# A change to a kernel

A Trainium2 kernel in Tile. Each change is traced through the code before it is run; then its result is given, and at the end why.

## The inputs

From the reference program:

~~~python
D_MODEL = 1024
BATCH = 1
SEQ = 512
DEPTH = 1
DEC_BATCH = 8
DEC_SEQ = 4
PAST_LEN = 4096
PAGE_SIZE = 128
N_RET_HEADS = 4
RET_HEAD_DIM = 256
D_RET = N_RET_HEADS * RET_HEAD_DIM
CHUNK = 128
D_CONV = D_MODEL
CONV_WIDTH = 31
N_MEM = 256
N_XA_HEADS = 4
XA_HEAD_DIM = 256
D_XA = N_XA_HEADS * XA_HEAD_DIM
N_BRANCH = 3
D_FF = 4 * D_MODEL
ROPE_BASE = 10000.0
EPS = 1e-6
D_IN = 4 * D_RET + 2 * D_CONV + D_XA + N_BRANCH * D_MODEL
SPLITS = (D_RET, 2 * D_RET, 3 * D_RET, 4 * D_RET, 4 * D_RET + 2 * D_CONV, 4 * D_RET + 2 * D_CONV + D_XA)
kernel_name = "gated_retention_conformer_memory_decoder_step"
_first_inputs = setup_inputs
_narrow_inputs = setup_inputs
~~~

The reference program's inputs, by name, type and shape:

~~~text
x_prompt: float32 [1, 512, 1024]
x_sample: float32 [8, 4, 1024]
mem_prompt: float32 [1, 256, 1024]
state_ret: float32 [1, 8, 4, 256, 256]
state_conv: float32 [1, 8, 30, 1024]
cache_mem_k: float32 [1, 8, 256, 4, 256]
cache_mem_v: float32 [1, 8, 256, 4, 256]
g_mix: float32 [1, 1024]
w_in: float32 [1, 1024, 10240]
ret_gn_g: float32 [1, 1024]
conv_w: float32 [1, 31, 1024]
conv_b: float32 [1, 1024]
conv_ln_g: float32 [1, 1024]
conv_ln_b: float32 [1, 1024]
w_conv_out: float32 [1, 1024, 1024]
w_out: float32 [1, 1024, 1024]
g_ffn: float32 [1, 1024]
w_up: float32 [1, 1024, 4096]
w_down: float32 [1, 4096, 1024]
g_mem: float32 [1, 1024]
w_mem_kv: float32 [1, 1024, 2048]
g_final: float32 [1024]
~~~

## The kernel

This version passes the check below. Parts that the changes do not touch are left out, as marked.

~~~python
from contextlib import ExitStack
import numpy as np
import concourse.bacc as bacc
import concourse.bass as bass
import concourse.tile as tile
from concourse import mybir
from concourse.bass_utils import run_bass_kernel_spmd
from concourse.masks import make_identity
F32 = mybir.dt.float32
F32R = mybir.dt.float32r
AF = mybir.ActivationFunctionType
ALU = mybir.AluOpType
# ... lines 13 to 57 left out
class Builder:
    def __init__(self, ctx, tc, a, o):
# ... lines 60 to 67 left out
        self.later = []
# ... lines 69 to 76 left out
        self.phase = self.tc.tile_pool(name="ffn", bufs=1, reuse_waits="tile")
# ... lines 78 to 111 left out
    def run(self, jobs, end=None):
        def lazy(j):
            g = j()
            if g is not None:
                yield from g
        gens = [lazy(j) for j in jobs]
        while gens:
            for g in list(gens):
                try:
                    next(g)
                except StopIteration:
                    gens.remove(g)
            if len(gens) == 1 and end is not None and self.taps and self.dve_ns < end and self.quota > 0:
                self.tap()
    def mm3(self, out, wh, wl, xh, xl, start, stop):
        mm = self.nc.tensor.matmul
        mm(out, wh, xh, start=start, stop=False)
        mm(out, wh, xl, start=False, stop=False)
        mm(out, wl, xh, start=False, stop=stop)
    def vec(self, n, j):
        return self.vecs[:, VEC[n] + j: VEC[n] + j + 1]
    def post(self, t, fn, ns=0, banks=1):
        self.posts.setdefault(t, []).append((fn, ns, banks))
    @staticmethod
    def two(ap):
        return ap.rearrange("p (a b) -> p a b", a=2)
    def load(self, t):
        if t >= len(self.chunks) or "parts" in self.chunks[t] or "products" in self.chunks[t]:
            return
        w, idx = self.chunks[t]["w"]
        ks = self.chunks[t]["ks"]
        if w == "w_mv":
            src = self.a[w][(idx - 8) // 4][:, 2 * (idx % 4):2 * (idx % 4) + 2].rearrange("p s (k c) -> p s k c", k=4)
        else:
            src = self.a[w][idx].rearrange("p (s k) c -> p s k c", s=2)
        if self.second:
            self.loaded[t] = []
            for k in ks:
                raw = self.mx.tile([P, 4, P], F32, name=self.name("raw"), tag="rawh", bufs=4)
                self.nc.sync.dma_start(out=raw, in_=src[:, k])
                self.loaded[t].append(raw)
            return
        if w == "w_out":
            if idx == 0:
                self.wraw = self.big("wraw", [P, 4, 2, 4, P])
            raw = self.wraw[:, idx]
        elif w in ("w_mem_kv", "w_mv") and idx % 6 > 1:
            if idx % 2 == 0:
                self.pair = self.mx.tile([P, 2, 2, 4, P], F32, name=self.name("raws"), tag="S8", bufs=2)
            raw = self.pair[:, idx % 2]
        else:
            raw = self.mx.tile([P, 2, 4, P], F32, name=self.name("raw"), tag="raw", bufs=2)
        self.nc.sync.dma_start(out=raw[:, :len(ks)], in_=src[:, ks[0]:ks[-1] + 1])
        self.loaded[t] = [raw[:, i] for i in range(len(ks))]
    def prep(self, t):
        if t >= len(self.chunks) or t not in self.loaded:
            return
        parts = []
        raws = self.loaded.pop(t)
        for raw in raws:
            hi = self.sb.tile([P, 4, P], F32R, name=self.name("whi"), tag="whi", bufs=4)
            lo = self.sb.tile([P, 4, P], F32R, name=self.name("wlo"), tag="wlo", bufs=4)
            self.nc.scalar.copy(hi, raw)
            parts.append((hi, lo))
        self.chunks[t]["parts"] = lambda: parts
        for raw, (hi, lo) in zip(raws, parts):
            yield
            self.tt(lo, raw, hi, ALU.subtract)
    def pe_cost(self, t):
        c = self.chunks[t]
        return len(c["hs"]) * len(c["ks"]) * 12 * (115 if c["n"] > 256 else 109)
    def up_rhs(self, h, k, s):
        return self.hs[k % 4][:, h, 2 * (k // 4) + s]
    def group_rhs(self, g):
        a = self.ag[g]
        return lambda h, k, s: a[:, h, k, s * HALF:(s + 1) * HALF]
    def pair_step(self, t):
        c = self.chunks[t]
        mm = self.nc.tensor.matmul
# ... lines 191 to 196 stand in the diff
                    mm(out, w[:, i], xs[i][:, h, SLOT[n]], start=(start and i == 0 and w is wh and h == 0),
                       stop=(i == 3 and w is wl), skip_group_check=True)
        s12, s3 = self.tmp("s12"), self.tmp("s3", HALF)
        s1, s2 = s12[:, :HALF], s12[:, HALF:]
        put = c["put"]
        product("m1", p, True)
        self.nc.scalar.copy(s1, p)
        self.units(1)
        product("m6", q, True)
        self.tt(s2, q, s1, ALU.add)
        self.units(1)
        product("m5", r, True)
        self.units(1)
        self.run([lambda: self.prep(t + 2), lambda: self.prep(t + 3)])
        self.load_to(t + 6)
        self.units(1)
        product("m7", q, False)
        self.tt(s3, q, s1, ALU.add)
        put(3, r, s3)
        self.units(1)
        product("m2", p, False)
        put(0, p, None)
        self.units(1)
        product("m4", q, False)
        put(2, q, s1)
        low = c["evac"](1)
        self.units(1)
        product("m3", r, False)
        put(1, r, s2)
        low()
        self.later.append(c["evac"](0))
        self.run([f() for f, _, _ in self.posts.pop(t, [])])
        self.pe_ns += 10500
        self.dve_ns = max(self.dve_ns, self.pe_ns)
    def load_to(self, t):
        while self.loads <= t:
            self.load(self.loads)
            self.loads += 1
    def units(self, n):
        for _ in range(n):
            next(self.wgen, None)
    def quarter(self, u, i):
        if u < 16:
            t = self.mx.tile([P, 4, P], F32, name=self.name("rq"), tag="rq%d" % i, bufs=1)
            src = self.a["w_up"][2 * u + i // 2].rearrange("p (s k) c -> p s k c", s=2)[:, i % 2]
        else:
            t = self.mx.tile([P, 4, P], F32, name=self.name("rq"), tag="rq%d" % (i % 4), bufs=1)
            src = self.a["w_last"][i % 4, i // 4]
        self.nc.sync.dma_start(out=t, in_=src)
        self.rq[(u, i)] = t
    def high(self, src):
        hi = self.mx.tile([P, 4, P], F32R, name=self.name("sh"), tag="sh", bufs=8)
        lo = self.mx.tile([P, 4, P], F32R, name=self.name("sl"), tag="sl", bufs=8)
        self.nc.scalar.copy(hi, src)
        return src, hi, lo
    def low(self, s):
        src, hi, lo = s
# ... lines 254 to 260 stand in the diff
            m1 = self.high(a11)
            self.tt(s3, a11, a21, ALU.subtract)
            yield
            self.tt(s2, a22, s3, ALU.subtract)
            yield
            m6 = self.high(s2)
            w["m1"] = self.low(m1)
            self.quarter(u + 1, 0)
            yield
            self.tt(a21, a21, a22, ALU.add)
            yield
            m5 = self.high(a21)
            w["m6"] = self.low(m6)
            yield
            m7 = self.high(s3)
            w["m5"] = self.low(m5)
            self.quarter(u + 1, 2)
            yield
            m2 = self.high(a12)
            w["m7"] = self.low(m7)
            yield
            m4 = self.high(a22)
            w["m2"] = self.low(m2)
            yield
            self.tt(a12, a12, s2, ALU.subtract)
            yield
            m3 = self.high(a12)
            w["m4"] = self.low(m4)
            self.quarter(u + 1, 3)
            yield
            w["m3"] = self.low(m3)
            self.quarter(u + 1, 1)
            yield
        held = []
        for h, x in ((0, None), (2, None), (None, 0), (3, None), (None, 1), (1, None), (None, 2), (None, 3),
                     (4, None), (5, None), (6, None), (7, None)):
            if h is None:
                self.scale_back(x)()
            else:
                held.append((h, self.high(self.rq[(16, h)])))
                if len(held) > 1:
                    self.residue(*held.pop(0))
            yield
        self.residue(*held.pop(0))
        yield
    def residue(self, i, r):
        self.res[i] = self.low(r)
        if i < 4:
            self.quarter(16, 4 + i)
    def step(self, t):
        c = self.chunks[t]
        if "products" in c:
            return self.pair_step(t)
        self.quota = c.get("quota", 99)
        pt = self.mv_step(t) if "mv" in c else c["last"]() if "last" in c else self.dense(c)
        self.pe_ns += self.pe_cost(t)
        self.dve_ns = max(self.dve_ns, self.pe_ns)
        self.after(t, c, pt)
    def dense(self, c):
        mm = self.nc.tensor.matmul
        pt = self.ps.tile([P, 2, 512], F32, name=self.name("pp"), tag="pp", bufs=2)
        parts = c["parts"]()
        n, nk = c["n"], 4 * len(c["ks"])
        x = c["rhs"]()
        if isinstance(x, tuple):
            x = lambda h, k, s, x=x: x[h][:, k, s * n:(s + 1) * n]
        for k in range(nk):
            w = [parts[k // 4][i][:, k % 4] for i in range(2)]
            for i, h in ((0, 0), (0, 1), (1, 0)):
                for s in c["hs"]:
                    mm(pt[:, s, :n], w[i], x(h, k, s), start=(k == 0 and i == h),
                       stop=(k == nk - 1 and i == 1))
        return pt
    def after(self, t, c, pt):
# ... lines 335 to 340 left out
        self.run([lambda: self.prep(t + 2)])
        if c.get("ffn"):
            self.load_to(t + 6)
        self.units(c.get("units", 0))
        later, self.later = self.later, []
        self.run(later)
        jobs = [lambda: c["evac"](pt)]
        if c.get("late"):
            self.run([f() for f, _, _ in posts])
            posts = []
        tails, banks = [], 0
        for f, _, nb in posts:
            if banks + nb > 4:
                self.run(jobs + tails, end)
# ... lines 355 to 359 left out
        if sum(ns for _, ns, _ in posts) > 1500:
            self.run(jobs, end)
            self.run(tails, end)
        else:
            self.run(jobs + tails, end)
# ... lines 365 to 367 left out
        while self.taps and self.dve_ns < end and self.quota > 0:
            self.tap()
    def flush(self, c):
        while self.taps and self.taps[0][0] <= c:
            self.taps.pop(0)[1]()
    def evac_mem(self, j):
        def f(pt):
            t = self.tmp("mkv", NM)
            self.nc.scalar.copy(t, pt[:, 0, :NM])
            self.post(self.index[("mem", j)] + 5, lambda: self.mk_scale(j, t))
# ... lines 378 to 706 left out
    def ret_scores(self, h):
# ... lines 708 to 714 left out
        def tail():
            self.sc = self.big("sc", [P, 2, SC_W], F32R)
            for pair in ((0, 1), (2, 3)):
                ts = []
                for jb in pair:
# ... lines 720 to 765 left out
            self.on = self.mx.tile([P, 4, 256], F32, name=self.name("on"), tag="P5")
# ... lines 767 to 816 left out
    def ret_upd(self, h, w, gs):
        b = {g: self.bank("up") for g in gs}
# ... lines 819 to 848 left out
        self.flush(49)
        b = self.mean_of(self.ysum)
        def tail():
            mean = self.tmp("mean")
            for s in range(2):
                self.nc.scalar.copy(mean[:, s * HALF:(s + 1) * HALF], b[s][:, :HALF])
            self.vsum = self.mx.tile([P, T], F32, name="vsum", tag="ysum")
            sqs = {}
            def sub(c):
                self.tt(self.y[:, c], self.y[:, c], mean, ALU.subtract)
                sqs[c] = self.vsum if c == 0 else self.tmp("sq")
                self.act(sqs[c], self.y[:, c], AF.Square)
            def add(c):
                self.tt(self.vsum, self.vsum, sqs[c], ALU.add)
            self.pipeline(50, NC8, [(0, sub), (2, lambda c: add(c) if c else None)])
        return tail
    def ln_var(self):
        self.flush(50)
        b = self.mean_of(self.vsum)
        def tail():
            r = self.tmp("lnr")
            for s in range(2):
                self.act(r[:, s * HALF:(s + 1) * HALF], b[s][:, :HALF], AF.Sqrt, bias=self.epsc)
            self.v("reciprocal", r, r)
            self.yh = self.big("yh", [P, NC8, T], F32R)
            self.yl = self.big("yl", [P, NC8, T], F32R)
            zs = {}
            def scale(c):
                self.stt(self.y[:, c], self.y[:, c], self.vec("ln_g", c), r, ALU.mult, ALU.mult)
                zs[c] = self.tmp("zs")
                self.act(zs[c], self.y[:, c], AF.Sigmoid, bias=self.vec("ln_b", c))
            def silu(c):
                z = self.y[:, c]
                self.stt(z, z, self.vec("ln_b", c), zs[c], ALU.add, ALU.mult)
                self.nc.scalar.copy(self.yh[:, c], z)
            def low(c):
                self.tt(self.yl[:, c], self.y[:, c], self.yh[:, c], ALU.subtract)
            self.pipeline(51, NC8, [(0, scale), (1, silu), (2, low)])
        return tail
    def conv_rhs(self):
        self.flush(51)
        return self.yh, self.yl
    def evac_conv_out(self, j):
        def f(pt):
            if j == 0:
                self.mh = self.big("mh", [P, NC8, T], F32R)
                self.ml = self.big("ml", [P, NC8, T], F32R)
            t = self.tmp("co")
            self.tt(self.two(t), pt[:, :, :HALF], self.two(self.g1[:, j]), ALU.mult)
            self.tt(t, t, self.m[:, j], ALU.add)
            yield from self.split(self.mh[:, j], self.ml[:, j], t)
        return f
    def evac_out(self, j):
        def f(pt):
            i, par = j // 2, j % 2
            if j == 0:
                self.x1 = self.big("x1", [P, NC8, T])
                self.ssq = self.mx.tile([P, T], F32, name="ssq", tag="ssq")
            if par == 0:
                self.hs.append(self.big("hs", [P, 2, 8, HALF], F32R))
                self.z = self.mx.tile([P, 4, HALF], F32, name=self.name("z"), tag="Z", bufs=2)
            h = self.hs[i][:, :, 2 * par:2 * par + 2]
            x = self.two(self.x1[:, j])
            self.tt(x, pt[:, :, :HALF], self.two(self.xin[j]), ALU.add)
            gf = self.vec("g_ffn", j)
            self.act(h[:, 0], x, AF.Copy, scale=gf)
            sq = self.ssq if j == 0 else self.tmp("sq")
            self.act(sq, self.x1[:, j], AF.Square)
            self.act(self.z[:, 2 * par:2 * par + 2], x, AF.Copy, scale=gf)
            yield
            self.stt(h[:, 1], x, gf, h[:, 0], ALU.mult, ALU.subtract)
# ... lines 920 to 926 stand in the diff
            self.tt(z[:, 1], z[:, 0], z[:, 1], ALU.subtract)
            self.tt(z[:, 0], z[:, 2], z[:, 0], ALU.subtract)
            self.tt(z[:, 2], z[:, 2], z[:, 1], ALU.subtract)
            self.tt(z[:, 3], z[:, 3], z[:, 2], ALU.subtract)
            yield
            yield from self.split(self.hs[i][:, 0, 4:], self.hs[i][:, 1, 4:], z)
        return tail
    def ffn_scale(self):
        b = self.mean_of(self.ssq)
        def tail():
            self.v2 = self.tmp("v2")
            for s in range(2):
                self.act(self.v2[:, s * HALF:(s + 1) * HALF], b[s][:, :HALF], AF.Identity, bias=self.epsc)
            self.rs2 = self.mx.tile([P, T], F32, name="rs2", tag="rs2")
            self.nc.scalar.copy(self.rs2, self.v2)
            self.act(self.mx.tile([P, 1], F32, name="warm", tag="warm"), self.epsc, AF.Sqrt)
        return tail
    def scale_x(self, j):
        def tail():
            self.tt(self.x1[:, j], self.x1[:, j], self.v2, ALU.mult)
        return tail
    def invert(self, i):
        def tail():
            r = self.rs2[:, 68 * i:68 * i + 68]
            self.v("reciprocal", r, r)
        return tail
    def act_tile(self, g):
        if g not in self.ag:
            self.ag[g] = self.big("a", [P, 2, 4, T], F32R)
        return self.ag[g]
    def evac_up(self, k):
        def f(pt):
            a = self.act_tile(0)
            r = self.tmp("r")
            self.act(self.two(r), pt[:, :, :HALF], AF.Relu)
            self.act(r, r, AF.Square)
            yield from self.split(a[:, 0, k], a[:, 1, k], r)
        return f
    def put_pair(self, u):
        def put(i, src, add):
            if i == 3:
                self.z = self.mx.tile([P, 4, HALF], F32, name=self.name("z"), tag="Z", bufs=2)
            d = self.z[:, ORDER[i]]
            if add is None:
                self.act(d, src, AF.Relu)
            else:
                self.tt(d, src, add, ALU.add)
        return put
    def evac_pair(self, u):
        def f(par):
            z, a = self.z[:, 2 * par:2 * par + 2], self.act_tile(u // 2)
            k = 2 * (u % 2) + par
            self.act(z if par else z[:, 0], z if par else z[:, 0], AF.Relu)
            self.act(z, z, AF.Square)
            def high():
                self.nc.scalar.copy(self.two(a[:, 0, k]), z)
            def low():
                self.tt(self.two(a[:, 1, k]), z, self.two(a[:, 0, k]), ALU.subtract)
            def scaled():
                self.tt(z, z, self.two(self.rs2), ALU.mult)
                high()
                self.later.append(low)
            if u > 13:
                return scaled
            high()
            return low
        return f
    def scale_back(self, j):
        def tail():
            self.tt(self.x1[:, j], self.x1[:, j], self.rs2, ALU.mult)
        return tail
    def evac_down(self, g, j):
        def f(pt):
            x = self.two(self.x1[:, j])
            self.tt(x, pt[:, :, :HALF], x, ALU.add)
        return f
    def last_step(self, j):
        pt = self.ps.tile([P, 2, 512], F32, name=self.name("pp"), tag="pp", bufs=2)
        a = self.ag[7]
        for k in range(4):
            wh, wl = [w[:, j % 4] for w in self.res[4 * (j // 4) + k]]
            self.mm3(pt[:, 0, :FIRST], wh, wl, a[:, 0, k, :FIRST], a[:, 1, k, :FIRST], k == 0, k == 3)
        return pt
    def evac_last(self, j):
        def f(pt):
            x = self.x1[:, j, :FIRST]
            if j > 1:
                self.tt(self.fsq, self.fsq, self.fsq7, ALU.add)
            self.tt(x, pt[:, 0, :FIRST], x, ALU.add)
            sq = self.tmp("sq", FIRST) if j else self.mx.tile([P, FIRST], F32, name="fsq", tag="ssq")
            self.act(sq, x, AF.Square)
            if j == 0:
                self.fsq = sq
            self.fsq7 = sq
        return f
    def residual(self, b):
        banks = [self.bank("xr") for _ in range(2)]
        for r in range(2):
            o = FIRST + r * P
            for j in range(4):
                self.nc.tensor.transpose(banks[r][:, j * P:(j + 1) * P], self.x1[:, 4 * b + j, o:o + P], self.ident)
        def tail():
            if b == 0:
                self.xr = self.big("xr", [P, 2, D])
                self.yr = self.big("yr", [P, 2, D])
                self.gf = self.big("gf", [P, D])
                self.nc.sync.dma_start(out=self.gf, in_=self.a["g_row"])
                self.acc = self.mx.tile([P, 8], F32, name="acc", tag="warm")
            for r in range(2):
                self.nc.scalar.copy(self.xr[:, r, 512 * b:512 * b + 512], banks[r])
        return tail
    def tok_step(self, r, b):
        pt = self.bank("tok")
        a, o = self.ag[7], FIRST + r * P
        for k in range(4):
            wh, wl = [self.wide(w) for w in self.res[4 * b + k]]
            xh, xl = [a[:, h, k, o:o + P] for h in range(2)]
            self.mm3(pt, xh, xl, wh, wl, k == 0, k == 3)
            if r == b == 0 and k == 1:
                self.fin = self.final()
        return pt
    def evac_tok(self, r, b):
        def f(pt):
            sl = slice(512 * b, 512 * b + 512)
            x, y, g = self.xr[:, r, sl], self.yr[:, r, sl], self.gf[:, sl]
            acc = self.acc[:, 4 * r:4 * r + 4]
            if r == b == 0:
                self.fin()
            self.tt(x, pt, x, ALU.add)
            self.act(self.tmp("sqd", 512), x, AF.Square, accum_out=acc[:, b:b + 1])
            if b == 0:
                self.tt(y, x, g, ALU.mult)
                yield
                self.v("tensor_scalar", acc[:, 2:3], acc[:, 0:1], 1.0 / D, EPS, op0=ALU.mult, op1=ALU.add)
                return
            self.act(acc[:, 3:4], acc[:, 1:2], AF.Sqrt, scale=1.0 / D, bias=acc[:, 2:3])
            if r:
                for j in range(5, 7):
                    self.item(j)
            yield
            yield
            self.v("reciprocal", acc[:, 3:4], acc[:, 3:4])
            self.act(self.yr[:, r, :512], self.yr[:, r, :512], AF.Copy, scale=acc[:, 3:4])
            self.stt(y, x, acc[:, 3:4], g, ALU.mult, ALU.mult)
            self.nc.scalar.dma_start(out=self.o["yr"][r][:, :512], in_=self.yr[:, r, :512])
            self.nc.sync.dma_start(out=self.o["yr"][r][:, 512:], in_=y)
            if r:
                self.item(7)
        return f
    def final(self):
        b = self.bank("fin")
        self.nc.tensor.matmul(b[:, :FIRST], self.ones, self.fsq, start=True, stop=False)
        self.nc.tensor.matmul(b[:, :FIRST], self.ones, self.fsq7, start=False, stop=True)
        def tail():
            self.fr = self.tmp("fr", FIRST)
            self.act(self.fr, b[:, :FIRST], AF.Sqrt, bias=self.epsc)
            self.v("reciprocal", self.fr, self.fr)
        return tail
    def item(self, j):
        x = self.x1[:, j, :FIRST]
        self.stt(x, x, self.vec("g_final", j), self.fr, ALU.mult, ALU.mult)
        if j % 2:
            self.nc.sync.dma_start(out=self.o["y"][:, j - 1:j + 1], in_=self.x1[:, j - 1:j + 1, :FIRST])
    def outs(self, js):
        def tail():
            for j in js:
                self.item(j)
                yield
        return tail
    def store(self, dst, src):
        self.post_now_store.append((dst, src))
    def cur(self, key):
        return self.index[key]
    def build(self):
        nc = self.nc
        self.post_now_store = []
        self.s8, self.vf, self.w = {}, {}, {}
        self.vecs = self.const("vecs", [P, NVEC])
        nc.scalar.dma_start(out=self.vecs[:, :64], in_=self.a["vecs"][:, :64])
        memt = [self.mx.tile([P, 2, NM], F32, name=self.name("memt"), tag="memt", bufs=4) for _ in range(4)]
        base = [("mem", j) for j in range(8)] + [("mv", b, i) for b in range(2) for i in range(4)]
        mix = [("qx", 0, 0), ("qx", 0, 1), ("qx", 1, 0), ("qx", 1, 1), ("qx", 2, 0), ("qx", 2, 1), ("g2", 0), ("g2", 1),
               ("qx", 3, 0), ("qx", 3, 1)] + [("g2", j) for j in range(2, 8)]
        for h in range(NH):
            for n in ("k", "q", "v"):
                mix += [(n, h, 0), (n, h, 1)]
            for c in range(2):
                mix += [("g", h, c), ("g0", h, c)]
        seq = list(base)
        glu = 0
        for i, k in enumerate(mix):
            while glu < 8 and GLU_AT[glu] == i:
                seq += [("a", glu), ("gt", glu)]
# ... lines 1120 to 1126 stand in the diff
        self.index = {k: i for i, k in enumerate(seq)}
        ix = self.index
        hx = lambda: (self.hh, self.hl)
        self.chunks = []
        for k in seq:
            n = k[0]
            d = dict(ahead=4, hs=(0, 1), ks=(0, 1), n=HALF, rhs=hx)
            if n == "mem":
                d.update(w=("w_mem_kv", k[1]), ahead=6, hs=(0,), n=NM, rhs=lambda: (self.memh, self.meml),
                         evac=self.evac_mem(k[1]))
            elif n == "mv":
                d.update(w=("w_mv", 8 + 4 * k[1] + k[2]), ahead=6, hs=(0,), n=NM, mv=k[1:], evac=self.evac_mv(*k[1:]))
            elif n == "qx":
                d.update(w=("w_in", 48 + 2 * k[1] + k[2]), evac=self.evac_qx(k[1], k[2]))
            elif n == "g2":
                d.update(w=("w_in", 72 + k[1]), evac=self.evac_gate2(k[1]))
            elif n == "a":
                d.update(w=("w_in", 32 + k[1]), evac=self.evac_a(k[1]))
            elif n == "gt":
                d.update(w=("w_in", 40 + k[1]), evac=self.evac_gt(k[1]))
            elif n in ("k", "q"):
                d.update(w=("w_in", (8 if n == "k" else 0) + 2 * k[1] + k[2]), evac=self.evac_rope(n, k[1], k[2]))
            elif n == "v":
                d.update(w=("w_in", 16 + 2 * k[1] + k[2]), evac=self.evac_v(k[1], k[2]))
            elif n == "g":
                d.update(w=("w_in", 24 + 2 * k[1] + k[2]), evac=self.evac_g(k[2]))
            elif n == "g0":
                d.update(w=("w_in", 56 + 2 * k[1] + k[2]), evac=self.evac_gate0(k[2]))
            elif n == "g1":
                d.update(w=("w_in", 64 + k[1]), evac=self.evac_gate1(k[1]))
            elif n == "co":
                d.update(w=("w_conv_out", k[1]), rhs=self.conv_rhs, evac=self.evac_conv_out(k[1]))
            elif n == "wo":
                d.update(w=("w_out", k[1]), rhs=lambda: (self.mh, self.ml), evac=self.evac_out(k[1]),
# ... lines 1161 to 1174 stand in the diff
                d.update(ks=(1,), last=lambda r=k[1], b=k[2]: self.tok_step(r, b), parts=None,
                         evac=self.evac_tok(k[1], k[2]))
            if n in ("up", "pair", "dn", "last", "tok"):
                d.update(ffn=True, ahead=4 if n == "up" else 0)
            self.chunks.append(d)
        first = [self.mx.tile([P, 4, P], F32, name=self.name("raw"), tag="raw0", bufs=2) for _ in range(2)]
        w0 = self.a["w_mem_kv"][0].rearrange("p (s k) c -> p s k c", s=2)
        for s in range(4):
            nc.sync.dma_start(out=memt[s], in_=self.a["memT"][:, 2 * s:2 * s + 2])
            if s < 2:
                nc.sync.dma_start(out=first[s], in_=w0[:, s])
        self.loaded[0] = first
        self.load(1)
        self.cc = self.const("cc", [P, NCC])
        nc.scalar.dma_start(out=self.cc, in_=self.a["cc"])
        nc.scalar.dma_start(out=self.vecs[:, 64:], in_=self.a["vecs"][:, 64:])
        xt = self.big("xt", [P, 4, D])
        xs = self.mx.tile([TS, D], F32, name="xs", tag="P5")
        def x_load(i):
            if i < 4:
                nc.sync.dma_start(out=xt[:, i], in_=self.a["xp"][i * P:(i + 1) * P])
            else:
                nc.sync.dma_start(out=xs, in_=self.a["xs"])
        self.epsc = self.const("epsc", [P, 1])
        nc.vector.memset(self.epsc, EPS)
        self.ident = self.const("ident", [P, P])
        make_identity(nc, self.ident)
        self.ones = self.const("ones", [P, P])
        nc.vector.memset(self.ones, 1.0 / D)
        self.qsp = self.const("qsp", [P, 2, 2, P])
        self.vst = self.const("vst", [P, 256], F32R)
        self.pm = self.mx.tile([P, 2, 2, P], F32, name="pm", tag="pk")
        self.qall = self.const("qall", [P, 2, P])
        for t in (self.qsp, self.pm, self.qall):
            nc.gpsimd.memset(t, 0.0)
        rstd = self.mx.tile([P, 7], F32, name="rstd", tag="rstd")
        nc.vector.memset(rstd, 1.0)
        dump = self.tmp("dump", 1)
        self.act(dump, self.epsc, AF.Sqrt)
        def square(x, i):
            p = x.shape[0]
            self.act(self.mx.tile([P, D], F32, name=self.name("sqd"), tag="ext", bufs=2)[:p], x, AF.Square,
                     accum_out=rstd[:p, i:i + 1])
        def normalise(xs, i):
            r = rstd[:, i:i + len(xs)]
            self.act(r, r, AF.Sqrt, scale=1.0 / D, bias=self.epsc)
            yield
            self.v("reciprocal", r, r)
            for n, x in enumerate(xs):
                yield
                if n:
                    self.v("tensor_scalar", x, x, r[:x.shape[0], n:n + 1], None, op0=ALU.mult)
                else:
                    self.act(x, x, AF.Copy, scale=r[:, n:n + 1])
        memhl = self.big("memhl", [P, 2, NC8, NM], F32R)
        self.memh, self.meml = memhl[:, 0], memhl[:, 1]
        mb = self.bank("warm")
        for _ in range(WARM):
            nc.tensor.matmul(mb[:, :P], self.ones, self.ones, start=True, stop=True)
        def mem_split(k):
            gm, src = self.vec("g_mem", k), memt[k // 2][:, k % 2]
            self.act(self.memh[:, k], src, AF.Copy, scale=gm)
            yield
            self.stt(self.meml[:, k], src, gm, self.memh[:, k], ALU.mult, ALU.subtract)
        def weight(i):
            hi = self.sb.tile([P, 4, P], F32R, name=self.name("whi"), tag="whi", bufs=4)
            lo = self.sb.tile([P, 4, P], F32R, name=self.name("wlo"), tag="wlo", bufs=4)
            parts0.append((hi, lo))
            yield from self.split(hi, lo, first[i])
        def mem_square(i):
            def tail():
# ... lines 1246 to 1257 left out
        for i in range(2):
            self.run([lambda: weight(i)] + [lambda k=k: mem_split(k) for k in range(4 * i, 4 * i + 4)])
        self.loaded.pop(0)
        self.chunks[0]["parts"] = lambda: parts0
        self.run([lambda: self.prep(1)])
        for i in range(2):
            self.post(1 + i, lambda i=i: mem_square(i))
        self.post(4, self.mem_rms, 900)
# ... lines 1266 to 1279 left out
                gm = self.vec("g_mix", k)
                self.act(self.hh[:, k, :SEQ], b, AF.Copy, scale=gm)
                yield
                self.stt(self.hl[:, k, :SEQ], b, gm, self.hh[:, k, :SEQ], ALU.mult, ALU.subtract)
            return tail
        def xs_transpose():
            b = self.bank("xst")
            for k in range(NC8):
                nc.tensor.transpose(b[:, k * TS:(k + 1) * TS], xs[:, k * P:(k + 1) * P], self.ident[:TS, :TS])
            def tail():
                g = self.vecs[:, VEC["g_mix"]:VEC["g_mix"] + 8].unsqueeze(2).to_broadcast([P, NC8, TS])
                t = self.tmp("xsg", NC8 * TS).rearrange("p (k t) -> p k t", k=NC8)
                self.tt(t, b[:, :NC8 * TS].rearrange("p (k t) -> p k t", k=NC8), g, ALU.mult)
                yield from self.split(self.hh[:, :, SEQ:], self.hl[:, :, SEQ:], t)
            return tail
        for i in range(5):
            self.post((0, 1, 3, 4, 5)[i], lambda i=i: (lambda: x_load(i)))
            self.post((3, 4, 5, 6, 7)[i], lambda i=i: (lambda: x_square(i)))
        self.post(5, lambda: (lambda: normalise([xt[:, 0], xt[:, 1]], 2)))
        self.post(8, lambda: (lambda: normalise([xt[:, 2], xt[:, 3], xs], 4)))
        for k in range(NC8):
            self.post((10, 11, 12, 12, 13, 13, 14, 15)[k], lambda k=k: x_transpose(k), 450)
        self.post(10, xs_transpose, 250)
        def consts():
            def tail():
                self.m = self.big("m", [P, NC8, T])
                self.y = self.big("y", [P, NC8, T])
                for w in range(2):
                    self.load_s8(self.a["cmk"][0, w], ("k", w))
                self.cs = self.const("cossin", [P, 2, T])
                nc.sync.dma_start(out=self.cs, in_=self.a["cs"])
            return tail
        self.post(ix[("mv", 1, 3)], consts)
        def at(key, d, fn, *args):
            self.post(ix[key] + d, lambda: fn(*args), *PE_NS.get(fn.__name__, (0, 0)))
        for h in range(NH):
            at(("qx", h, 1), 1, self.xa1, h)
            at(("qx", h, 1), 3, self.xa2, h)
            at(("qx", h, 1), 4, self.xa3, h)
            at(("qx", h, 1), 5, self.xa4, h)
            assert ix[("g2", 2 * h)] > ix[("qx", h, 1)] + 5
            if h < 3:
                assert ix[("qx", h + 1, 1)] + 1 > ix[("qx", h, 1)] + 4
        def dec_load(h):
            def tail():
                self.dec = self.mx.tile([P, SEQ + P + TS], F32, name=self.name("dec"), tag="dec")
                nc.sync.dma_start(out=self.dec, in_=self.a["dec"][h])
            return tail
        for h in range(NH):
            at(("k", h, 0), 0, dec_load, h)
            at(("k", h, 1), 3, self.ret_k, h)
            at(("q", h, 1), 2, self.ret_scores, h)
            at(("v", h, 1), 1, self.ret_intra_s, h)
            at(("v", h, 1), 2, self.ret_v, h)
            at(("v", h, 1), 3, self.ret_o, h)
            at(("g0", h, 1), 0, self.ret_state, h)
            at(("g0", h, 1), 1, self.ret_back, h)
            for i in range(4):
                k, d = (("g0", h, 1), (2, 3, 4, 4)[i]) if h < 3 else (("co", 0), UPD3 + i)
                at(k, d, self.ret_upd, h, i // 2, (2 * (i % 2), 2 * (i % 2) + 1))
            if h < 3:
                for w in range(2):
                    at(("g0", h, 1), 5 + 2 * w, self.load_s8, self.a["st"][h + 1, w], ("s", w))
        at(("g", 3, 0), 0, self.ln_mean)
        at(("g1", 1), 0, self.ln_var)
        for b in range(2):
            at(("last", 3 + 2 * b), 0, self.residual, b)
        at(("tok", 0, 1), 0, lambda: self.outs(range(3)))
        at(("tok", 1, 0), 0, lambda: self.outs(range(3, 5)))
        self.xin = {}
        def xin_load(j):
            def tail():
# ... lines 1352 to 1365 stand in the diff
            at(("dn", 3, i), 0, self.invert, i)
            if i > 3:
                at(("dn", 6, 4 + i // 2), 0, self.scale_back, i)
        pending = []
        for t in range(len(self.chunks)):
            if t == ix[("wo", 0)]:
                self.second_phase()
                for j in range(2):
                    xin_load(j)()
            self.step(t)
            for dst, src in pending:
                nc.sync.dma_start(out=dst, in_=src)
            pending = self.post_now_store
            self.post_now_store = []
        self.flush(99)
        self.phase.__exit__(None, None, None)
def _constants():
    f = np.float32
    inv = np.power(10000.0, -np.arange(0, 256, 2, dtype=f).astype(np.float64) / 256).astype(f)
    pos = np.concatenate([np.arange(SEQ), np.tile(4096 + np.arange(NS), NB)]).astype(f)
    ang = (pos[None, :] * inv[:, None]).astype(np.float64)
    cs = np.stack([np.cos(ang), np.sin(ang)], axis=1).astype(f)
    gam = 1.0 - np.exp2(-5.0 - np.arange(NH, dtype=np.float64))
    j = np.arange(P)
    diff = np.arange(SEQ)[None, :] - j[:, None]
    dec = np.where(diff >= 0, gam[:, None, None] ** np.maximum(diff, 0)[None], 0.0) * SCALE
    s = np.arange(P)
    ok, b, i = (s % 32) < 8, 2 * (s // 32) + (s % 32) // 4, s % 4
    b2, part = s // 16, (s % 16) // 4
    same = (part < 2)[:, None] & ok[None, :] & (b2[:, None] == b[None, :]) & (i[:, None] <= i[None, :])
    msk = np.where(same[None], gam[:, None, None] ** (-(i[None, :, None] + 1.0)), 0.0) * SCALE
    kds = gam[:, None, None] ** (3.0 - np.tile(np.arange(NS), NB)[None, None, :]) * SCALE + np.zeros((1, P, 1))
    cc = np.zeros((P, NCC))
    for h in range(NH):
        for blk in range(4):
            cc[:, C_KDEC + 4 * h + blk] = gam[h] ** (511 - (P * blk + j)) * SCALE
        cc[:, C_GQ + h] = gam[h] ** (i + 1.0)
        for w in range(2):
            cc[:, C_PAR + w] = (b2 % 2 == w) & (part < 3)
        cc[:, C_G4 + h] = gam[h] ** 4
    return cs, np.concatenate([dec, msk, kds], axis=2).astype(f), cc.astype(f)
def _tiles(w):
    k, n = w.shape
    return w.reshape(k // D, NC8, P, n // P, P).transpose(0, 3, 2, 1, 4).reshape(-1, P, NC8, P)
def _rows(x):
    return x.reshape(x.shape[0], NC8, P).transpose(2, 1, 0)
def kernel(**inputs):
    f = {k: np.asarray(v) for k, v in inputs.items()}
    cs, dec, cc = _constants()
    xs = np.concatenate([f["x_prompt"][0], f["x_sample"].reshape(TS, D)], axis=0)
    cols = [f[n].reshape(NC8, P).T for n in
            ("g_mix", "ret_gn_g", "conv_b", "conv_ln_g", "conv_ln_b", "g_ffn", "g_mem", "g_final")]
    cols.append(f["conv_w"][0].reshape(CW, NC8, P).transpose(2, 1, 0).reshape(P, NC8 * CW))
    sconv = np.zeros((P, NC8, NB, XS), np.float32)
    sconv[:, :, :, :EXT] = f["state_conv"][0].reshape(NB, EXT, NC8, P).transpose(3, 2, 0, 1)
    ck = f["cache_mem_k"][0].reshape(4, 2, NM, NH, 2, P).transpose(3, 1, 5, 0, 4, 2)
    cv = f["cache_mem_v"][0].reshape(4, 2, 2, P, NH, 256).transpose(4, 1, 3, 0, 2, 5)
    st = f["state_ret"][0].reshape(4, 2, NH, 2, P, 256).transpose(2, 1, 4, 0, 3, 5)
    ins = {
        "xT": _rows(xs), "xp": f["x_prompt"][0], "xs": f["x_sample"].reshape(TS, D), "memT": _rows(f["mem_prompt"][0]),
        "vecs": np.concatenate(cols, axis=1),
        "cs": cs, "dec": dec, "cc": cc,
        "sconv": sconv.reshape(P, NC8, NB * XS), "cmk": ck, "cmv": cv, "st": st,
        "w_mem_kv": _tiles(f["w_mem_kv"][0][:, :D]),
        "w_mv": f["w_mem_kv"][0][:, D:].reshape(NC8, P, 2, 512).transpose(2, 1, 0, 3), "w_in": _tiles(f["w_in"][0]),
        "w_conv_out": _tiles(f["w_conv_out"][0]), "w_out": _tiles(f["w_out"][0]),
        "w_up": _tiles(f["w_up"][0])[:, :, [0, 2, 4, 6, 1, 3, 5, 7]], "w_down": _tiles(f["w_down"][0]),
        "w_last": f["w_down"][0][-512:].reshape(4, P, 2, 4, P).transpose(0, 2, 1, 3, 4),
        "g_row": np.broadcast_to(f["g_final"], (P, D)),
    }
    ins = {k: np.ascontiguousarray(v) for k, v in ins.items()}
    outs = {"y": (P, NC8, FIRST), "yr": (2, P, D), "mkv": (8, P, NM), "mv": (2, 2, P, 512), "stp": (NH, P, 512), "sts": (NH, 2, P, 4, 2, 256),
# ... lines 1438 to 1458 left out
~~~

## The check

Each version is built for the chip and then run in the instruction-level simulator with its race detector on. The run must end, and the outputs must be finite and agree with the reference within bounds. A version can fail by a data race, a semaphore race, a deadlock, NaN or inf, wrong values, a read of memory that it has not written, or a refusal by the build. The simulator fills memory that was never written with NaN and refuses most reads of bytes that still belong to an earlier tile. Tile gives a tile its slot at its first write; tiles of one tag take their slots in the order in which the code first writes them, while other ready work may be reordered; a deadlock over slots is found when the kernel is built.

## Change 1, to the kernel above

~~~diff
--- before.py
+++ after.py
@@ -191,6 +191,8 @@
         p, q, r = [self.bank(n)[:, :HALF] for n in "pqr"]
         wts, xs = c["products"](), c["slots"]()
         def product(n, out, start):
+            while n not in wts:
+                self.units(1)
             wh, wl = wts[n]
             for i in range(4):
                 for w, h in ((wh, 0), (wh, 1), (wl, 0)):
@@ -254,7 +256,7 @@
         self.tt(lo, src, hi, ALU.subtract)
         return hi, lo
     def weights(self):
-        for u in range(2, 16):
+        for u in range(1, 16):
             a11, a12, a21, a22 = [self.rq[(u, i)] for i in range(4)]
             s3, s2 = [self.mx.tile([P, 4, P], F32, name=self.name("s"), tag="ss", bufs=2) for _ in range(2)]
             w = self.wp[u] = {}
@@ -920,7 +922,7 @@
             if j:
                 self.tt(self.ssq, self.ssq, sq, ALU.add)
             if par:
-                self.post(self.index[("wo", j + 1) if j < 7 else ("up", 1)], lambda z=self.z: self.sums(i, z))
+                self.post(self.index[("wo", j + 1) if j < 7 else ("up", 0)], lambda z=self.z: self.sums(i, z))
         return f
     def sums(self, i, z):
         def tail():
@@ -1120,7 +1122,7 @@
                 glu += 1
             seq.append(k)
         seq += [("g1", j) for j in range(8)] + [("co", j) for j in range(8)] + [("wo", j) for j in range(8)]
-        seq += [("up", k) for k in range(4)]
+        seq += [("up", 0), ("up", 1), ("pair", 1)]
         for u in range(2, 16):
             seq += [("pair", u)] + [("dn", u // 2 - 1, 4 * (u % 2) + j) for j in range(4)]
         seq += [("last", j) for j in range(8)] + [("tok", r, b) for r in range(2) for b in range(2)]
@@ -1161,14 +1163,14 @@
                          units=k[1] // 6)
             elif n == "up":
                 d.update(w=("w_up", k[1]), late=k[1] == 0, rhs=lambda: self.up_rhs, evac=self.evac_up(k[1]),
-                         units=2 + k[1] // 2)
+                         units=3 + k[1])
             elif n == "pair":
                 d.update(products=lambda u=k[1]: self.wp.pop(u), slots=lambda: self.hs, put=self.put_pair(k[1]),
                          evac=self.evac_pair(k[1]))
             elif n == "dn":
                 g = k[1]
                 d.update(w=("w_down", 8 * (g // 2) + k[2]), ks=(g % 2,), rhs=lambda g=g: self.group_rhs(g),
-                         evac=self.evac_down(g, k[2]), units=1 + (g == 6 and k[2] > 3))
+                         evac=self.evac_down(g, k[2]), units=1 + (g == 6 and k[2] > 3 or g in (1, 2)))
             elif n == "last":
                 d.update(ks=(1,), hs=(0,), last=lambda j=k[1]: self.last_step(j), parts=None, evac=self.evac_last(k[1]))
             else:
@@ -1352,14 +1354,14 @@
                 self.xin[j] = self.tmp("xin")
                 nc.sync.dma_start(out=self.xin[j], in_=self.a["xT"][:, j])
             return tail
-        self.loads = ix[("pair", 2)]
+        self.loads = ix[("pair", 1)]
         self.hs, self.ag, self.rq, self.wp, self.res = [], {}, {}, {}, {}
         self.wgen = self.weights()
         for j in range(2, 8):
             at(("wo", j), -2, xin_load, j)
         at(("wo", 7), 1, self.ffn_scale)
         for i in range(4):
-            at(("wo", 2 + i), 0, lambda i=i: (lambda: self.quarter(2, (0, 2, 3, 1)[i])))
+            at(("wo", 2 + i), 0, lambda i=i: (lambda: self.quarter(1, (0, 2, 3, 1)[i])))
         for j in range(8):
             at(("pair", 2) if j < 2 else ("dn", 0, j - 2) if j < 6 else ("pair", 3), 0, self.scale_x, j)
         for i in range(8):
~~~

### Trace

1. The hunks in order.
- `product` gains `while n not in wts: self.units(1)`; it touches the dict `wts` and the generator `wgen`.
- `weights` starts at u=1; tags `rq0`..`rq3`, `ss`, `sh`, `sl`.
- The post of `sums` for j=7 moves from ("up", 1) to ("up", 0); `hs[3]` and tag `Z`.
- The sequence loses ("up", 2) and ("up", 3) and gains ("pair", 1) directly before ("pair", 2).
- `units` becomes 3+k for "up", and 2 for dn groups 1 and 2.
- `self.loads` starts at ("pair", 1), and the early quarters are those of u=1.

2. Does the new `while` end? `wts` is the dict that `self.wp.pop(u)` returns, and `weights` keeps filling the same object through `w`. One u has 11 yields. Units before pair 1: wo 6 and wo 7 give 1 each (`units=k[1] // 6`), up 0 gives 3, up 1 gives 4, so 9. After nine steps of u=1, m1, m6, m5, m7 and m2 are present; m4 comes at step 10 and m3 at step 11. The pair calls `units(1)` seven times, and m4 is wanted after six of them. The key arrives before each use, so the loop does not spin.

3. Are the quarters of u=1 there when the generator first runs? They are posted at wo 2..5, and the first unit runs in `after` of wo 6. `self.rq[(1, i)]` therefore exists. `src = w_up[2*1 + i//2]` gives tiles 2 and 3, exactly those of the dropped up 2 and up 3.

4. Are the `rq` tags (bufs=1) reused safely? `quarter(2, 0)` at step 3 follows `low(m1)`, the last read of a11. `quarter(2, 2)` at step 6 follows `low(m5)`. `quarter(2, 3)` at step 10 follows `low(m4)`, and `quarter(2, 1)` at step 11 follows `low(m3)`. Each new write is emitted behind the old tile's last read, so no slot cycle arises here.

5. Pair 2's weights: 9+7=16 units by the end of pair 1, of which 11 finish u=1 and 5 start u=2. `wp[2]` exists and holds m1 and m6. m5 comes at step 6, after the first unit of pair 2. The supply holds.

6. Is `hs[3]` complete before pair 1? evac_out(7) posts `sums` at index wo7+1 = up 0, during `after(wo 7)`. In `after(up 0)`, `late` runs the posts before the evacuation: `self.run([f() for f, _, _ in posts])`. The split into `hs[3][:, :, 4:]` is emitted there, two chunks ahead of pair 1. Closed.

7. dn weights: `load_to(t + 6)` in `after(up 0)` reaches dn(0,2). Pair 1 preps t+2 = dn(0,0) and t+3 = dn(0,1). Pair 2 finds dn(0,1) already popped (`t not in self.loaded` returns) and preps dn(0,2). That is three live `whi`/`wlo` pairs of four. Fine.

8. Who writes the activation group 0? `evac_up(0)` and `evac_up(1)` fill `a[:, 0, k]` and `a[:, 1, k]` for k=0 and 1. Pair 1 has `act_tile(1 // 2)` = tile 0 and k = 2*(1%2)+par, so k=2 for par 0 and k=3 for par 1. The indices match what up 2 and up 3 filled.

9. When is each part written? For par 1, `low = c["evac"](1)` emits the high part and `low()` runs inside the pair, so k=3 is complete. For par 0, `self.later.append(c["evac"](0))`: with u=1, `if u > 13` is false, so `high()` is emitted at once and `low` is only returned. The write `self.tt(self.two(a[:, 1, 2]), ...)` waits in `self.later`.

10. Who empties `self.later`, and when? The printed place is `after`: `later, self.later = self.later, []` then `self.run(later)`. `pair_step` is printed whole; it appends and never drains, and `step` returns from it (`return self.pair_step(t)`) before `after`. The `units` calls reach only `weights`, which does not touch `later`.

11. The sequence by hand: up 0, up 1, pair 1, pair 2, dn(0,0), dn(0,1)... After pair 1, `later` holds one entry (low of group 0, k=2). Pair 2 adds a second (low of group 1, k=0). Then `step(dn(0,0))` first evaluates `pt = ... self.dense(c)` and calls `self.after` only afterwards. The dense loop with `rhs=self.group_rhs(0)`, k=0..3, reads `a[:, h, k, s * HALF:(s + 1) * HALF]` for h=0 and h=1, so at k=2 it reads `a[:, 1, 2, :]`, both halves. That read is emitted before the only write of those bytes.

12. Did the older order avoid it? Pair 2 was followed by dn(0,0), which reads group 0 while pair 2's low goes to group 1. Pair 3 (group 1) is followed by dn(0,4..7), whose `after` drains before pair 4 and dn(1,0). A dn step of the previous group always stood between a pair and its group's first reader. At pair 1 that step is missing, since another pair follows directly.

13. Can scheduling mend it? Tile derives dependencies from the order in which accesses are recorded. The matmul recorded first becomes a reader without a producer, and the subtract recorded later must wait for it. The read is therefore ordered, just wrongly, and no data race arises. Its bytes were never written by tile `a`, which has its slot from the first write in `evac_up(0)`. They hold either untouched fill or an earlier tile's data; the pool layout in `big` is left out. The matmul on dn(0,0) meets them on every schedule.

14. Does `Z` (bufs=2) deadlock over the deferred low? Pair 1's z and pair 2's z occupy both slots. The drain in `after(dn(0,0))` emits their last reads before pair 3 writes a third. No cycle.

15. Weighing: weights, quarters, sums and loads hold on the printed lines. Lines left out could name ("up", 2), but nothing printed does. The certain fault is dn(0,0)'s read of the low half of group 0, k=2, before its subtract. The forecast is a refusal as a read of unwritten bytes or an earlier tile's bytes; NaN in the output is the second possibility if the fill were to flow on.

Verdict before the run: it reads memory that it has not written, or goes out of bounds (chance of passing: 4 in 100).

### Result

The version deadlocked.

~~~text
DeadlockException: Deadlock detected!
Tile sh_1509_10963 (needed by I-10965, InstTensorCopy from kernel.py::252) is waiting for a slot of tag 'sh' of pool 'ffn' (bufs=8); all of that tag's slots are held by sh_1469_10716, sh_1473_10749, sh_1479_10786, sh_1481_10790, sh_1489_10815, sh_1491_10832, sh_1498_10859, sh_1505_10898.
Tile rq_1520_11011 (needed by I-11012, InstDMACopy from kernel.py::247) is waiting for a slot of tag 'rq2' of pool 'ffn' (bufs=1); all of that tag's slots are held by rq_1483_10794.
If the tiles on a line above must be live at the same time, raise bufs= for their tag or give some of them another tag.
  line 1444, in kernel: with tile.TileContext(nc) as tc, ExitStack() as ctx:
~~~

## Trying a fix

All eight `sh` slots are held, from sh_1469_10716 to sh_1505_10898; `high` wants a ninth, and quarter rq_1520 waits behind it. A u needs 11 units and makes seven `sh`. Before pair 3, `wgen` stands 5 steps into u=3; the kernel before the change stood at 12 before every pair. `g in (1, 2)` adds 16 where 7 are missing: 17 before pair 7. After it, dn(2,4) asks u=9's m6 while u=8's seven wait for pair 8 and u=9's m1 for pair 9. Likely ACT holds dn(2,7)'s weight copy behind that copy, and dn(2,7) precedes pair 8. Seven extra units, on dn(1,1) to dn(1,7), restore 12 before pair 6. Trace steps 9 to 11 hold too: pair 1's deferred low needs a drain before dn(0,0).

~~~diff
--- before.py
+++ after.py
@@ -227,4 +227,6 @@
         put(1, r, s2)
         low()
+        later, self.later = self.later, []
+        self.run(later)
         self.later.append(c["evac"](0))
         self.run([f() for f, _, _ in self.posts.pop(t, [])])
@@ -1171,5 +1173,5 @@
                 g = k[1]
                 d.update(w=("w_down", 8 * (g // 2) + k[2]), ks=(g % 2,), rhs=lambda g=g: self.group_rhs(g),
-                         evac=self.evac_down(g, k[2]), units=1 + (g == 6 and k[2] > 3 or g in (1, 2)))
+                         evac=self.evac_down(g, k[2]), units=1 + (g == 6 and k[2] > 3 or g == 1 and k[2] > 0))
             elif n == "last":
                 d.update(ks=(1,), hs=(0,), last=lambda j=k[1]: self.last_step(j), parts=None, evac=self.evac_last(k[1]))
~~~

The positions before pairs 3, 4, 5 and 6 become 5, 5, 8 and 12, and stay at 12, so at most eight `sh` are outstanding before a pair, as before the change. Every key still arrives before its product. Draining in pair 2 records the low of group 0, k=2, before dn(0,0) reads it; both `Z` tiles fit. The message came after pair 7, so earlier slots did schedule. Left-out lines and numerical bounds remain the risk. Chance of passing: 87 in 100.

The patched version passed the check.

The run confirms the two edits together; neither was tried alone, the reading about ACT stays likely, and the patched version was not run on a chip. The patch cures the slot cycle and records pair 1's deferred low before its reader. It gives up nine of the sixteen extra units, and pair 1's low no longer waits past pair 2. In pairs 14 and 15 the new drain also runs at once the low that `scaled` has just put in `self.later` for par 1. By the printed order the drain could also stand in `step`, before `self.dense(c)`; that was not run.

## Why change 1 failed

Two rules matter, and the first stopped the build. A slot of `sh` passes to a later tile only when a pair's product has read the tile in it, so a write beyond the eight of `bufs=8` waits for a product. It deadlocks only when that product stands behind work that the waiting write holds up: the 17 steps before pair 7 ask for eleven `sh`, and that still scheduled. One unit per dn step and seven per pair equalled the 11 steps of a `u`, which kept the earlier lead constant. Second, a read takes its data from writes recorded before it; before the change a drain in `after` always stood between a pair and its group's first dense read.

On a chip. The build stops while the instructions are being ordered, so no program exists and nothing reaches a chip.

The trace in hindsight. Step 1 recorded "2 for dn groups 1 and 2", but no later step counted it. Step 5 stopped at pair 2 with "The supply holds": it asked only whether weights come early enough, not whether they come too early for `bufs=8`. Step 4 checked `rq` reuse for the first trips alone, and step 14 checked deadlock only for `Z`. Running the units on gives 5 steps before pair 4, then 9, 13 and 17 before pairs 5, 6 and 7, and 21 before pair 8.

The numbers of steps 2 and 5 are right. The second fault, of steps 9 to 12, fits the printed order, but no run showed it: the build stopped first, and the patched version drains `self.later` inside the next pair. Step 15 called that fault certain to be met, overlooking a stop at build. Its "weights, quarters, sums and loads hold" was false for the weights and, behind them, for the quarters.

To carry over. When a change alters how many steps a prefetching generator takes per loop, tabulate its lead over the consumer through middle trips and compare the live tiles with `bufs`, for running too far ahead as well as too late. Where they exceed `bufs`, ask whether the release of a slot depends on work behind the waiting write.
